# A change to a kernel

A Trainium2 kernel in raw Bass. Each change is traced through the code before it is run; then its result is given, and at the end why.

## The inputs

From the reference program:

~~~python
D_MODEL = 1024
BATCH = 1
SEQ = 512
DEPTH = 1
DEC_BATCH = 8
DEC_SEQ = 4
PAST_LEN = 4096
PAGE_SIZE = 128
HEAD_DIM = D_MODEL // 16
NSA_HEADS = 6
NSA_KV_HEADS = 2
NSA_GROUP = NSA_HEADS // NSA_KV_HEADS
NSA_WIDTH = NSA_HEADS * HEAD_DIM
NSA_KV_WIDTH = NSA_KV_HEADS * HEAD_DIM
CMP_BLOCK = 32
CMP_STRIDE = 16
CMP_HIDDEN = 2 * HEAD_DIM
SLC_BLOCK = 64
SLC_TOP = 8
NSA_WINDOW = 512
FORCE_SCORE = 1.0e4
DIL_PAIRS = ((128, 1), (512, 4), (2048, 16))
DIL_HEADS_PER_PAIR = 2
DIL_HEADS = DIL_HEADS_PER_PAIR * len(DIL_PAIRS)
DIL_WIDTH = DIL_HEADS * HEAD_DIM
POOL_WINDOWS = (2, 4, 8, 16)
POOL_WIDTH = D_MODEL // 4
POOL_GROUP_WIDTH = POOL_WIDTH // len(POOL_WINDOWS)
POOL_BUF = max(POOL_WINDOWS) - 1
MIX_WIDTH = NSA_WIDTH + DIL_WIDTH + POOL_WIDTH
IN_SPLITS = (NSA_WIDTH, 6 * NSA_KV_WIDTH, 3 * NSA_HEADS, 3 * DIL_WIDTH, POOL_WIDTH)
IN_COLS = sum(IN_SPLITS)
D_FF = 2816
Q_BLOCK = 128
NORM_EPS = 1e-6
SCALE = HEAD_DIM ** -0.5
~~~

The reference program's inputs, by name, type and shape:

~~~text
x_prompt: float32 [1, 512, 1024]
x_sample: float32 [8, 4, 1024]
cache_cmp_kv: float32 [1, 320, 128, 2, 2, 64]
cache_slc_kv: float32 [1, 320, 128, 2, 2, 64]
cache_win_kv: float32 [1, 8, 512, 2, 2, 64]
cache_dil0_kv: float32 [1, 8, 128, 2, 2, 64]
cache_dil1_kv: float32 [1, 8, 512, 2, 2, 64]
cache_dil2_kv: float32 [1, 8, 2048, 2, 2, 64]
state_pool: float32 [1, 8, 15, 256]
page_table: int32 [8, 32]
w_in: float32 [1, 1024, 2578]
w_out: float32 [1, 1024, 1024]
norm_gain: float32 [1, 3, 1024]
qk_gain: float32 [1, 6, 64]
ffn_in: float32 [1, 2, 1024, 5632]
ffn_out: float32 [1, 2, 2816, 1024]
cmp_w1: float32 [1, 2, 2048, 128]
cmp_b1: float32 [1, 2, 128]
cmp_w2: float32 [1, 2, 128, 64]
pool_w: float32 [1, 4, 64, 64]
pool_scale: float32 [1, 256]
~~~

## The kernel

This version passes the check below. Parts that the changes do not touch are left out, as marked.

~~~python
from contextlib import ExitStack
import numpy as np
import concourse.bass as bass
from concourse import mybir
F32 = mybir.dt.float32
F32R = mybir.dt.float32r
I32 = mybir.dt.int32
U32 = mybir.dt.uint32
ALU = mybir.AluOpType
ACT = mybir.ActivationFunctionType
AX = mybir.AxisListType
P = 128
D = 1024
KD = D // P
TP, NB, TS = 512, 8, 4
NS = NB * TS
T = TP + NS
HALF = T // 2
# ... lines 19 to 25 left out
COLS = 2578
SLOT = BCH * P
RING = 4
# ... lines 29 to 58 left out
CL, CN = const_layout()
# ... lines 60 to 120 left out
def build(nc, I, O):
    ctx = ExitStack()
    with ctx:
# ... lines 124 to 128 left out
        FLOATS = dict(XT=KD * T, H=KD * T, BIG=5 * COLS, WR=2 * RING * SLOT, QTR=11 * TP, CKT=NB * 256, CV=NB * 2 * P,
                      VV=5 * 640, CO=CN, GB=4 * HALF)
# ... lines 131 to 139 left out
        XT = put("XT", [P, KD, T], "XT")
        HN = put("HN", [P, KD * T], "H")
        HNH = put("HNH", [P, KD, T], "H", dt=F32R)
        BIG = put("BIG", [P, 5 * COLS], "BIG")
        HIDH = put("HIDH", [P, BCH, T], "BIG", dt=F32R)
        HIDL = put("HIDL", [P, BCH, T], "BIG", BCH * T, dt=F32R)
        WR = put("WR", [P, 2 * RING * SLOT], "WR")
        WLO = put("WLO", [P, RING, SLOT], "WR", dt=F32R)
        WHI = put("WHI", [P, RING, SLOT], "WR", RING * SLOT, dt=F32R)
        QTR = put("QTR", [P, 11 * TP], "QTR")
        HNL = put("HNL", [P, KD, T], "QTR", dt=F32R)
        HNS = put("HNS", [P, KD, P], "QTR", KD * T, dt=F32R)
        CKT = put("CKT", [P, NB, 256], "CKT")
        CV = put("CV", [P, NB, 2, P], "CV")
        VV = put("VV", [P, 5, 640], "VV")
        CO = put("CO", [P, CN], "CO")
        GB = put("GB", [P, 2, 2, HALF], "GB")
# ... lines 157 to 174 left out
        QN = sb("QN", [P, 11, NS])
# ... lines 176 to 179 left out
        PS = ctx.enter_context(nc.psum_tensor("PS", [P, 8, 512], F32))
        HNk = HN[:, :].rearrange("p (k t) -> p k t", k=KD)
        MIXT = HNk
        MIXH, MIXL = HNL, HNH
        PROJ = BIG[:, :].rearrange("p (t c) -> p t c", t=5)
        QT = QTR[:, :].rearrange("p (m t) -> p m t", m=11)
        RAW = WR[:, 0:RING * SLOT].rearrange("p (s n) -> p s n", s=RING)
        HNF = QTR[:, 0:KD * T].rearrange("p (k t) -> p k t", k=KD)
        HIDF = BIG[:, BCH * T:2 * BCH * T].rearrange("p (n t) -> p n t", n=BCH)
# ... lines 189 to 191 left out
        ident, ones = const("ident"), const("ones")
        eps = const("eps")
        RB = GB[:, 0, :, :]
        SQ, SQA = GB[:, 0, :, :], GB[:, 1, :, :]
        ld = {n: sem("ld_" + n) for n in ("const", "cw1", "small", "x", "page", "cw1b", "pieces")}
        d_ch = sem("dve_chain")
        g_rows = [sem("g_rows0"), sem("g_rows1")]
        ix = sem("page_index_steps")
        cw_parts = sem("cw1_parts")
        x_tr, x_ev = sem("x_tr"), sem("x_ev")
# ... lines 202 to 206 left out
        rs = [{n: sem(f"rms{r}_{n}") for n in ("sq", "sum", "root", "f", "hi", "lo")} for r in range(3)]
# ... lines 208 to 217 left out
        sc = {n: sem("sc_" + n) for n in ("gx", "gm", "s", "mx", "mt", "dg", "bc", "sub", "exp", "sum", "den",
# ... lines 219 to 224 left out
        wo_ev = sem("wo_ev")
        mx = {n: sem("mix_" + n) for n in ("hi", "lo")}
        y_tr, y_ev, y_out = sem("y_tr"), sem("y_ev"), sem("y_out")
# ... lines 228 to 234 stand in the diff
        CHUNK = 2 * 2 * 2 * PCW
        PTX = [put(f"PT{n}", [P, 2, 2, 2, PCW], r, at + n % 2 * CHUNK, dt=F32R)
               for n, (r, at) in enumerate((("BIG", 8192), ("BIG", 8192), ("H", 0), ("H", 0)))]
        HIDC = BIG[:, 12320:12832].rearrange("p (u n) -> p u n", u=2)
# ... lines 239 to 245 stand in the diff
        QP = VV[:, :, :].rearrange("p a b -> p (a b)")[:, 0:5 * 384].rearrange("p (t g h d) -> p t g h d", t=5, g=3, h=2)
        SQT = GB[:, :, :, :].rearrange("p a b c -> p (a b c)")
        CW1B = WR[:, 0:4096].rearrange("p (v c e) -> p v c e", v=2, c=16)
        PCS = HN[0:32, 0:4096]
        o = 8192
        UT = WR[:, o:o + 1056].rearrange("p (c t) -> p c t", c=2)
        UTS = WR[:, o + 1056:o + 1360].rearrange("p (c b t) -> p c b t", c=2, b=NB)
        PTC = WR[:, o + 1360:o + 2384].rearrange("p (v s n) -> p v s n", v=2, s=8)
        HRW = WR[0:63, 4096 + 3208:4096 + 3464]
        HIDP = WR[:, o + 2384:o + 2512].rearrange("p (q n) -> p q n", q=4)
        PST = WR[0:120, o + 2512:o + 2768]
        CKTP = WR[:, o + 2768:o + 2800]
        CVPZ = WR[:, o + 2800:o + 2928]
        CVP = CVPZ[0:31, :]
        CKP = WR[0:31, o + 2928:o + 3056]
        T1 = BIG[:, 6400:7456].rearrange("p (c t) -> p c t", c=2)
        T2 = BIG[:, 7456:8512].rearrange("p (c t) -> p c t", c=2)
        T1S = BIG[:, 8512:8816].rearrange("p (c b t) -> p c b t", c=2, b=NB)
        T2S = BIG[:, 8816:9120].rearrange("p (c b t) -> p c b t", c=2, b=NB)
        DL = BIG[:, 9120:10144].rearrange("p (c t) -> p c t", c=2)
        DLS = BIG[:, 10144:10208].rearrange("p (c b t) -> p c b t", c=2, b=NB)
        PHD = BIG[:, 10208:10240].rearrange("p (c t) -> p c t", c=2)
        CKPS = BIG[0:31, 10240:10368]
        SB = BIG[:, 0:4608].rearrange("p (u b n) -> p u b n", u=3, b=3)
        PTS = BIG[:, 4608:6144].rearrange("p (u n) -> p u n", u=3)
        SC = BIG[:, 12032:12800].rearrange("p (h n) -> p h n", h=6)
        SS = SM[:, 0:110].rearrange("p (t n) -> p t n", t=5)
        QZ = put("QZ", [P, 2, 12, P], "CKT")
# ... lines 274 to 280 left out
        def tile_rows(tt):
            return P if tt < QT_TILES else NS
        def tok(tt):
            return slice(tt * P, tt * P + tile_rows(tt))
# ... lines 285 to 301 left out
        KV = [WR[:, 0:TS * KVT], BIG[:, 0:TS * KVT]]
        VVf = VV[:, :, :].rearrange("p a b -> p (a b)")
        GBf = GB[:, :, :, :].rearrange("p a b c -> p (a b c)")
        KWIN = [BIG[:, 8704:9728], WR[:, 8704:9728]]
        KDL1 = [BIG[:, 9728:10752], WR[:, 9728:10752]]
        KDL2 = [BIG[:, 10752:11776], VVf[:, 0:1024]]
        KDL0 = [BIG[:, 11776:12032], VVf[:, 1024:1280]]
# ... lines 309 to 311 left out
        DEC = put("DEC", [P, 9280], "QTR")
# ... lines 313 to 325 left out
        CS = WR[:, 4096:8192]
# ... lines 327 to 333 left out
        GX = CS[0:NS, 1994:2570].rearrange("p (c n) -> p c n", c=3)
# ... lines 335 to 345 left out
        for b in range(NB + 1):
            names = [("T", b, x) for x in range(1 if b else 0, 4)] if b < NB else []
            names += [("EW", b - 1), ("ED", b - 1)] if b else []
            names += [("T", b, x) for x in range(4, 8)] if b < NB else []
            names += [("F", b - 1)] if b else []
            names += [("EA", b)] if b < NB else []
            names += [("T", b + 1, 0)] if b + 1 < NB else []
# ... lines 353 to 361 left out
        def windows(V, link, u, a, b_, dl, n0, n, head):
            src, dst = u, a
            for step, w in enumerate((2, 4, 8, 16)):
# ... lines 365 to 370 left out
                if head:
                    hd = const("pool_head")[r, c * 16:(c + 1) * 16]
                    link(V.tensor_tensor(PHD[r, c, :], dst[r, c, n0:n0 + 16], hd, ALU.mult))
                    V.tensor_tensor(dl[r, c, 0:16], PHD[r, c, :], u[r, c, n0:n0 + 16], ALU.subtract)
# ... lines 375 to 378 left out
                if head:
                    link(V.tensor_tensor(d, dst[r, c][..., m:n], pw.to_broadcast([HD, n - m]), ALU.mult))
                    ins = V.tensor_tensor(d, d, u[r, c][..., m:n], ALU.subtract)
                else:
                    ins = V.scalar_tensor_tensor(d, dst[r, c][..., m:n], pw, u[r, c][..., m:n], ALU.mult, ALU.subtract)
# ... lines 384 to 386 left out
            return ins
        @block.sync
        def _(sp):
# ... lines 390 to 400 stand in the diff
                src = I["ffn_in"][0, f].rearrange("(k p) n -> p k n", p=P)
                for gs in range(2):
                    sl = (first + gs) % RING
# ... lines 404 to 407 left out
            def ffn_loads(f):
                for blk in range(2):
# ... lines 410 to 427 left out
                    src = I["ffn_out"][0, f].rearrange("(k p) n -> p k n", p=P)[:, blk * BCH:(blk + 1) * BCH, :]
# ... lines 429 to 434 left out
            w_in = I["w_in"][0].rearrange("(k p) n -> p k n", p=P)
# ... lines 436 to 450 left out
            sp.dma_start(PST, I["state_pool"][0].rearrange("b t c -> (b t) c")).then_inc(ld["pieces"], 16)
            sp.dma_start(PCS, cmp_p.rearrange("(p s) c -> p (s c)", s=16)).then_inc(ld["pieces"], 16)
            sp.dma_start(CW1B, I["cmp_w1"][0].rearrange("v (c p) e -> p v c e", p=P)).then_inc(ld["cw1b"], 16)
            def states():
# ... lines 455 to 457 left out
                yield O["cmp_s"].rearrange("a b t x h d -> (a b t) (x h d)"), PROJ[0:NS, 4, C_CMP:C_CMP + 256]
                yield u_p, PROJ[P - 15:P, 3, C_U:C_U + 256]
                yield u_s[:, 11:15, :], PROJ[0:NS, 4, C_U:C_U + 256]
                for name, c in (("slc", C_SLCK), ("win", C_WINK)):
                    yield flat(name + "_p")[0].rearrange("(t p) c -> p t c", p=P), PROJ[:, 0:4, c:c + 256]
                yield O["slc_s"].rearrange("a b t x h d -> (a b t) (x h d)"), PROJ[0:NS, 4, C_SLCK:C_SLCK + 256]
                yield flat("win_s")[:, 508:512, :], PROJ[0:NS, 4, C_WINK:C_WINK + 256]
                for g, (w, _) in enumerate(WDIL):
                    n = min(w, TP) // P
                    for x, c in enumerate((C_KB + g * P, C_VB + g * P)):
                        yield (flat(f"dil{g}_p")[0].rearrange("(t p) c -> p t c", p=P)[:, :, x * P:(x + 1) * P],
                               PROJ[:, 4 - n:4, c:c + P])
                        yield flat(f"dil{g}_s")[:, w - TS:w, x * P:(x + 1) * P], PROJ[0:NS, 4, c:c + P]
# ... lines 471 to 478 left out
            def load_wd(b):
                x = b % 2
                sp.dma_start(KWIN[x], I["cache_win_kv"][0, b].rearrange("(p j) x h d -> p (j x h d)", j=4))\
                    .then_inc(ld_wd[x], 16)
                sp.dma_start(KDL0[x], I["cache_dil0_kv"][0, b].rearrange("p x h d -> p (x h d)")).then_inc(ld_wd[x], 16)
                sp.dma_start(KDL1[x], I["cache_dil1_kv"][0, b].rearrange("(p j) x h d -> p (j x h d)", j=4))\
                    .then_inc(ld_wd[x], 16)
                sp.dma_start(KDL2[x], I["cache_dil2_kv"][0, b].rearrange("(p j) x h d -> p j (x h d)", j=16)[:, 0:4, :])\
# ... lines 487 to 499 left out
            sp.dma_start(MASK, I["consts"][:, CN:CN + MASK_COLS]).then_inc(ld_mask, 16)
# ... lines 501 to 506 left out
            w_out = I["w_out"][0].rearrange("(k p) n -> p k n", p=P)
# ... lines 508 to 514 left out
            for tt in range(5):
                R = tile_rows(tt)
                sp.wait_ge(y_ev, 2 * (tt + 1))
                dst = O["y_p"][0, tt * P:(tt + 1) * P, :] if tt < 4 else O["y_s"].rearrange("b t n -> (b t) n")
                sp.dma_start(dst, YO[0:R, tt, :]).then_inc(y_out, 16)
# ... lines 520 to 522 left out
        @block.gpsimd
        def _(pool):
            cmp_rows = I["cache_cmp_kv"][0].rearrange("n (r s) x h d -> (n r) (s x h d)", s=16)
            slc_rows = I["cache_slc_kv"][0].rearrange("n (r s) x h d -> (n r) (s x h d)", s=4)
# ... lines 527 to 533 stand in the diff
                    pool.indirect_dma_start(PB[b % 2][:, half, :], None, cmp_rows,
                                            bass.IndirectOffsetOnAxis(ap=IXC[:, half, b:b + 1], axis=0))\
                        .then_inc(g_rows[b % 2], 16)
            pieces = []
            copied = 0
            for name, src, w in (("dil2_s", "cache_dil2_kv", 2048), ("dil1_s", "cache_dil1_kv", 512),
                                 ("win_s", "cache_win_kv", 512), ("dil0_s", "cache_dil0_kv", 128)):
                for b in range(NB):
                    pieces.append((O[name][0, b].rearrange("t x h d -> t (x h d)")[0:w - TS, :],
                                   I[src][0, b].rearrange("t x h d -> t (x h d)")[TS:w, :], copied))
                    copied += w - TS
            pieces.append((O["pool_s"][0][:, 0:15 - TS], I["state_pool"][0][:, TS:15], copied))
# ... lines 546 to 592 left out
            pool.sem_inc(sa["zero"], 1)
            load_slc(1)
            for b in range(2, NB):
                pool.wait_ge(sa["pva"], b - 1)
# ... lines 597 to 615 stand in the diff
                pe.wait_ge(rs[r]["sq"], 1)
# ... lines 617 to 625 stand in the diff
                    pe.wait_ge(g_rows[b % 2], 32 * (b // 2 + 1))
                if X >= 2:
                    pe.wait_ge(ev_dve, 2 * (X - 2) + p + 1)
                for j in range(2):
                    c = (4 * q + 2 * j + p) * 256 + kv * P
                    for half in range(2):
                        mm = pe.transpose(PS[:, 2 * (X % 2) + p, j * 256 + half * P:j * 256 + (half + 1) * P],
                                          PB[b % 2][:, half, c:c + P], ident)
                mm.then_inc(t_done, 1)
# ... lines 635 to 640 stand in the diff
                for x in range(4):
                    j, c = x // 2, x % 2
                    w = 8 * c + 2 * q + j
                    hi, lo = CW1H[:, kv, w, :], CW1L[kv][:, w, :]
                    pe.matmul(out, hi, pt[:, 0, j, :, c:c + 256], start=(q == 0 and x == 0), stop=False)
                    pe.matmul(out, hi, pt[:, 1, j, :, c:c + 256], start=False, stop=False)
                    mm = pe.matmul(out, lo, pt[:, 0, j, :, c:c + 256], start=False, stop=(q == 3 and x == 3))
                    if x == 3:
                        mm.then_inc(m_done, 1)
                    if x in after:
# ... lines 651 to 666 stand in the diff
            for X in range(NCH):
                after = {}
                if X + 2 < NCH:
                    after = {2 * p + 1: (lambda X=X, p=p: turn_pieces(X + 2, p)) for p in range(2)}
                elif X == NCH - 1:
# ... lines 672 to 677 stand in the diff
            def three(out, a, b, first, last):
                pe.matmul(out, a[0], b[0], start=first, stop=False)
                pe.matmul(out, a[0], b[1], start=False, stop=False)
# ... lines 681 to 735 left out
            for b in range(NB):
                for ct in range(2):
                    n = 2 * b + ct
                    mm = pe.transpose(PS[:, (2, 3, 6, 7)[n // 4], (n % 4) * P:(n % 4 + 1) * P], CK[:, n * P:(n + 1) * P],
                                      ident)
            mm.then_inc(ck_t, 1)
            def token_sums():
# ... lines 743 to 745 left out
                for tt in range(4):
# ... lines 747 to 749 left out
                mm.then_inc(rs[1]["sum"], 1)
            for c in range(NCG):
# ... lines 752 to 755 left out
                for tt in range(5):
# ... lines 757 to 777 left out
                    if tt == 4:
# ... lines 779 to 787 left out
            for m in range(ITEMS):
# ... lines 789 to 791 left out
                for tt in range(5):
                    R = tile_rows(tt)
                    src = QP[0:R, tt, m, :, :].rearrange("p h d -> p (h d)") if m < 3 else \
                        PROJ[0:R, tt, pcol[m]:pcol[m] + P]
                    dst = PS[:, 2 * (m % 4), tt * P:(tt + 1) * P] if tt < 4 else PS[:, 2 * (m % 4) + 1, 0:NS]
                    mm = pe.transpose(dst, src, ident[0:R, 0:R])
# ... lines 798 to 800 left out
            pe.wait_ge(ld["pieces"], 32)
            for c in range(2):
                mm = pe.transpose(PS[:, 4, c * P:c * P + 120], PST[:, c * P:(c + 1) * P], ident[0:120, 0:120])
            mm.then_inc(po["st"], 1)
            for kv in range(2):
                for s in range(16):
                    c = s * 256 + kv * P
                    mm = pe.transpose(PS[:, kv, s * 32:(s + 1) * 32], PCS[:, c:c + P], ident[0:32, 0:32])
                mm.then_inc(pc["tr"], 1)
            pe.wait_ge(sc["gx"], 1)
            for c in range(3):
                mm = pe.matmul(PS[:, 6 + c // 2, c % 2 * 192:(c % 2 + 1) * 192], ones[0:NS, :], GX[:, c, :],
# ... lines 813 to 815 left out
            for ct in range(2):
                for b in range(NB):
                    c = ct * 192 + b * 24
                    mm = pe.matmul(PS[:, 5, c:c + 24], CKT[:, b, ct * P:(ct + 1) * P], QA[:, b, :], start=True, stop=True)
            mm.then_inc(sc["s"], 1)
            def rows_max():
                pe.wait_ge(sc["mx"], 1)
                for n in range(2):
                    mm = pe.transpose(PS[0:96, 5, n * P:(n + 1) * P], MXC[:, n * 96:(n + 1) * 96], ident)
# ... lines 825 to 830 left out
            def spread_sum():
                pe.wait_ge(sc["sum"], 1)
                pe.matmul(PS[:, 7, 0:192], ones, SUC, start=True, stop=True).then_inc(sc["den"], 1)
            def importance():
                pe.wait_ge(sc["im"], 1)
                for ct in range(2):
                    mm = pe.transpose(PS[0:64, 5, ct * P:(ct + 1) * P], IMT[:, ct, :], ident)
                mm.then_inc(sc["imt"], 1)
                for b in range(NB):
                    for ct in range(2):
                        mm = pe.matmul(PS[:, 6, b * 24:(b + 1) * 24], CV[:, b, ct, :], ECM[:, ct, b * 24:(b + 1) * 24],
# ... lines 842 to 848 stand in the diff
                    for s in range(8):
                        mm = pe.matmul(PS[0:63, 2, kv * P:(kv + 1) * P], PTC[:, kv, s, c:c + 63],
                                       CW1B[:, kv, 8 * c + s, :], start=(c == 0 and s == 0), stop=(c == 1 and s == 7))
# ... lines 852 to 856 left out
            for kv in range(2):
                mm = pe.transpose(PS[:, 2, 256 + 64 * kv:256 + 64 * kv + 63], HRW[:, kv * P:(kv + 1) * P],
                                  ident[0:63, 0:63])
# ... lines 860 to 868 left out
            for c in range(2):
                for q in range(2):
                    r = slice(q * HD, (q + 1) * HD)
                    pe.matmul(PS[r, c, 0:TP], PW[r, c, :], DL[r, c, :], start=True, stop=True)
                    mm = pe.matmul(PS[r, 4, c * NS:(c + 1) * NS], PW[r, c, :],
# ... lines 874 to 876 left out
            pe.transpose(PS[0:SEL7, 7, 0:64], ROWS.rearrange("p s r -> p (s r)"), ident[0:64, 0:64]).then_inc(sc["turn"], 1)
            pe.wait_ge(pc["n"], 1)
            pe.transpose(PS[:, 2, 0:31], CKP, ident[0:31, 0:31]).then_inc(pc["t"], 1)
# ... lines 880 to 904 left out
            def turn(u, x):
# ... lines 906 to 909 left out
                if U["nsa"] and x == 2:
                    pe.wait_ge(pa["cp"], U["i"] + 1)
                    pe.transpose(PS[:, 3 + B % 2, 0:P], SC[:, U["hq"], :], ident).then_inc(pa["t"], 1)
                    return
                pe.wait_ge(pa["p"], U["s0"] + x + 1)
                for y in range(U["i"] + 1 - U["br"][x]["j0"]):
                    mm = pe.transpose(PS[:, 3 + B % 2, y * P:(y + 1) * P], SB[:, u % 3, x, y * P:(y + 1) * P], ident)
# ... lines 917 to 959 left out
                turns(("T", b, x), tiles, w)
            def scores(b, x):
                kt = KTB[(NGR * b + x) % 3]
                pe.wait_ge(sa["copied"], TURN["T", b, x] + 1)
# ... lines 964 to 1081 left out
            for tt in range(5):
                R = tile_rows(tt)
                for hf in range(2):
                    x = 2 * tt + hf
                    if x >= 4:
                        pe.wait_ge(y_ev, x - 3)
                    for k in range(4):
                        mm = pe.transpose(PS[0:R, x % 4, k * P:(k + 1) * P], XT[:, 4 * hf + k, tok(tt)], ident)
                    mm.then_inc(y_tr, 1)
        @block.scalar
        def _(act):
            act.dma_start(NG[:, :, :], I["norm_gain"][0].rearrange("r (k p) -> p r k", p=P)).then_inc(ld["small"], 16)
            act.dma_start(QG[:, :, :].rearrange("p a d -> p (a d)"),
                          I["qk_gain"].rearrange("l a d -> l (a d)").to_broadcast([P, 6 * HD])).then_inc(ld["small"], 16)
            act.dma_start(PT8[:, :], I["page_table"]).then_inc(ld["small"], 16)
            act.dma_start(B1[:, :], I["cmp_b1"][0].rearrange("v e -> e v")).then_inc(ld["small"], 16)
            act.dma_start(W2[:, :, :], I["cmp_w2"][0].rearrange("v e d -> e v d")).then_inc(ld["small"], 16)
            for q in range(2):
# ... lines 1100 to 1106 stand in the diff
                act.activation(WHI[:, sl, 0:n], RAW[:, sl, 0:n], ACT.Copy).then_inc(w_hi, 1)
            def evac_hi(X, p):
                act.wait_ge(t_done, 2 * X + p + 1)
                if X >= 4:
                    act.wait_ge(m_done, X - 3)
                for h in range(2):
                    last = act.activation(PTX[X % 4][p * HD:(p + 1) * HD, 0, :, h, 0:256],
                                          PS[h * HD:(h + 1) * HD, 2 * (X % 2) + p, :].rearrange("p (j n) -> p j n", j=2),
                                          ACT.Copy)
# ... lines 1116 to 1121 stand in the diff
                               bias=B1[:, n % 2:n % 2 + 1]).then_inc(silu_done, 1)
            def rms(r):
                if r == 0:
# ... lines 1125 to 1140 stand in the diff
                    rms(0)
                if X % 4 == 3:
                    silu(X // 4)
            def parts(r):
                for hf in range(2):
                    t = slice(hf * HALF, (hf + 1) * HALF)
                    for k in range(KD):
                        act.wait_ge(rs[r]["f"], hf * KD + k + 1)
                        act.activation(HNH[:, k, t], HNF[:, k, t], ACT.Copy).then_inc(rs[r]["hi"], 1)
            def ffn(f, after):
                for blk in range(2):
                    L0 = L_FFN[f] + blk * L_BLOCK
                    e0 = blk * (BCH + KD)
                    def chunk(m, it, step, nxt):
# ... lines 1155 to 1159 left out
                        act.activation(GB[:, e % 2, :, :], PS[:, 4 * (e % 2):4 * (e % 2) + 2, 0:HALF], ACT.Silu)\
# ... lines 1161 to 1163 left out
                        act.activation(HIDH[:, row, :], HIDF[:, row, :], ACT.Copy).then_inc(ff[f]["hi"], 1)
# ... lines 1165 to 1169 left out
                    for oc in range(KD):
# ... lines 1171 to 1174 left out
                        elif after:
                            lead(LO + oc + 2, after)
# ... lines 1177 to 1179 left out
                        if f == 0 and blk == 1:
                            act.wait_ge(rs[1]["f"], oc + 1)
                            act.activation(HNH[:, oc, 0:TP], HNF[:, oc, 0:TP], ACT.Copy)
                            act.activation(HNS[:, oc, 0:NS], HNF[:, oc, TP:T], ACT.Copy).then_inc(rs[1]["hi"], 1)
            parts(0)
            ffn(0, KH * CG)
            act.wait_ge(rs[1]["sum"], 1)
            act.activation(RT[:, 0:4], PS[:, 5, 0:4], ACT.Sqrt, bias=eps, scale=1.0 / D)
            act.activation(RT[0:2 * NS, 4:5], PS[0:2 * NS, 5, 4:5], ACT.Sqrt, bias=eps[0:2 * NS, :], scale=1.0 / D)\
# ... lines 1189 to 1193 left out
            for x in range(5 * NCG):
                c, tt = x // 5, x % 5
                R, n = tile_rows(tt), min(CG, COLS - c * CG)
                if tt == 0 and c + 1 < NCG:
# ... lines 1198 to 1201 left out
                rows = slice(0, P) if tt < 4 else slice(NS, 2 * NS)
                act.activation(PROJ[0:R, tt, c * CG:c * CG + n], PS[rows, x % 8, 0:n], ACT.Copy,
                               scale=RT[rows, tt:tt + 1]).then_inc(pj_ev, 1)
                for m, nh, off in due.get(x, []):
# ... lines 1206 to 1208 left out
                    act.activation(SS[0:NS, 4, ss], SS[0:NS, 4, ss], ACT.Sqrt, bias=eps[0:NS, :], scale=1.0 / HD)\
# ... lines 1210 to 1212 left out
            for m in range(ITEMS):
                act.wait_ge(qt_mm, m + 1)
                dst = QT[:, m, :] if m < IT_U else UT[:, m - IT_U, 16:528]
                act.activation(dst, PS[:, 2 * (m % 4), :], ACT.Copy).then_inc(qt_act, 1)
# ... lines 1217 to 1219 left out
            for rr, ts in both:
                for at, c, n in ((0, C_SLCV, P), (P, C_WINV, P), (256, C_VB, 384)):
                    act.activation(VV[0:rr, ts, at:at + n], PROJ[0:rr, ts, c:c + n], ACT.Copy).then_inc(qt_act, 1)
# ... lines 1223 to 1232 left out
            act.activation(HRW, PS[0:63, 2, 0:2 * P], ACT.Copy).then_inc(pc["rows"], 1)
# ... lines 1234 to 1241 left out
            for c in range(2):
                act.activation(MIXT[:, 6 + c, 0:TP], PS[:, c, :], ACT.Copy, scale=PSC[:, c:c + 1]).then_inc(po["ev"], 1)
# ... lines 1244 to 1258 left out
            def tevac(u):
                U = units[u]
                for x in range(3):
# ... lines 1262 to 1266 left out
                    act.activation(PTS[:, B % 3, 0:n], PS[:, 3 + B % 2, 0:n], ACT.Copy).then_inc(pa["tev"], 1)
# ... lines 1268 to 1298 left out
            act.activation(VN[64:96, 3 * P:4 * P], new[:, 4 * P:5 * P], ACT.Copy).then_inc(sa["vn"], 1)
            for b in range(NB + 1):
# ... lines 1301 to 1317 left out
                if b:
                    act.wait_ge(sa["pvb"], b)
                    act.wait_ge(sa["rib"], b)
                    act.activation(OEB[0:24, 0:P], PS[0:24, 7, 0:P], ACT.Copy, scale=RIB[0:24, :])
                    act.activation(OEB[32:40, :], PS[32:40, 7, P:4 * P], ACT.Copy, scale=RIB[32:40, :])\
# ... lines 1323 to 1334 left out
                if b < NB:
# ... lines 1336 to 1344 left out
                    for t in range(TS):
                        r = slice(32 * t, 32 * t + 6)
                        last = act.activation(OEA[r, :], PS[r, 6, t * P:(t + 1) * P], ACT.Copy, scale=RIA[r, :])
# ... lines 1348 to 1353 left out
            for k in range(KD):
                act.activation(MIXH[:, k, :], MIXT[:, k, :], ACT.Copy).then_inc(mx["hi"], 1)
# ... lines 1356 to 1360 left out
            for x in range(1, 10, 2):
# ... lines 1362 to 1364 left out
                act.activation(YO[0:R, x // 2, 512:1024], PS[0:R, x % 4, :], ACT.Copy).then_inc(y_ev, 1)
        @block.vector
        def _(dve):
            n_link = [0]
            def link(ins):
                n_link[0] += 1
# ... lines 1371 to 1386 stand in the diff
                    link(V.tensor_tensor(SQA, x, x, ALU.mult))
                    return
                link(V.tensor_tensor(SQ, x, x, ALU.mult))
                ins = V.tensor_tensor(SQA, SQA, SQ, ALU.add)
                if k < KD - 1:
                    link(ins)
                else:
                    ins.then_inc(rs[r]["sq"], 1)
# ... lines 1395 to 1401 stand in the diff
                V.tensor_tensor(WLO[:, sl, 0:n], RAW[:, sl, 0:n], WHI[:, sl, 0:n].bitcast(F32), ALU.subtract)\
                    .then_inc(w_lo, 1)
            def evac_lo(X, p):
                dve.wait_ge(ev_act, 2 * X + p + 1)
                for h in range(2):
                    pt = PTX[X % 4][p * HD:(p + 1) * HD, :, :, h, 0:256]
                    src = PS[h * HD:(h + 1) * HD, 2 * (X % 2) + p, :].rearrange("p (j n) -> p j n", j=2)
                    last = V.tensor_tensor(pt[:, 1], src, pt[:, 0].bitcast(F32), ALU.subtract)
                last.then_inc(ev_dve, 1)
            CKb = CK.rearrange("p (b c n) -> p b c n", b=NB, c=2)
            def rows_out(n):
# ... lines 1413 to 1422 stand in the diff
                for p in range(2):
                    evac_lo(X, p)
            for X in range(NCH):
# ... lines 1426 to 1431 stand in the diff
                    remain(0, KD * P)
                    remain(1, KD * P)
                    inverse()
# ... lines 1435 to 1447 left out
            def hn(r):
                if r:
                    dve.wait_ge(rs[r]["root"], 1)
                else:
                    V.memset(HNS[:, :, 2 * NS:P].bitcast(F32), 0.0)
                for hf in range(2):
# ... lines 1454 to 1456 left out
                    for k in range(KD + 1):
                        if k < KD:
                            V.scalar_tensor_tensor(HNF[:, k, t], XT[:, k, t], NG[:, r, k:k + 1], RB[:, hf, :],
                                                   ALU.mult, ALU.mult).then_inc(rs[r]["f"], 1)
                        if k:
                            dve.wait_ge(rs[r]["hi"], hf * KD + k)
                            V.tensor_tensor(HNL[:, k - 1, t], HNF[:, k - 1, t], HNH[:, k - 1, t].bitcast(F32),
                                            ALU.subtract).then_inc(rs[r]["lo"], 1)
            def ffn(f, after):
                for blk in range(2):
                    L0 = L_FFN[f] + blk * L_BLOCK
                    e0 = blk * (BCH + KD)
                    def hid_lo(m, it, step):
# ... lines 1470 to 1472 left out
                        V.tensor_tensor(HIDL[:, row, :], HIDF[:, row, :], HIDH[:, row, :].bitcast(F32), ALU.subtract)\
                            .then_inc(ff[f]["lo"], 1)
                    def chunk(m, it, step, nxt):
# ... lines 1476 to 1481 left out
                        V.tensor_tensor(HIDF[:, row, :].rearrange("p a (h t) -> p (a h) t", h=2), GB[:, e % 2, :, :],
# ... lines 1483 to 1489 left out
                    for oc in range(KD):
# ... lines 1491 to 1495 left out
                        elif after:
                            remain(LO + oc + 2, after)
                        dve.wait_ge(w_used, LO + oc + 1)
                        x = XT[:, oc, :].rearrange("p (h t) -> p h t", h=2)
# ... lines 1500 to 1505 left out
                        if f == 0 and blk == 1:
                            dve.wait_ge(ff[f]["free"], 2 + eo + oc + 1)
                            V.tensor_scalar(HNF[:, oc, :], XT[:, oc, :], NG[:, 1, oc:oc + 1], None, ALU.mult)\
                                .then_inc(rs[1]["f"], 1)
                            square(1, oc)
                            dve.wait_ge(rs[1]["hi"], oc + 1)
                            V.tensor_tensor(HNS[:, oc, NS:2 * NS], HNF[:, oc, TP:T], HNS[:, oc, 0:NS].bitcast(F32),
                                            ALU.subtract)
# ... lines 1514 to 1519 stand in the diff
            for n in range(4):
                last = V.tensor_copy(CKT[:, 2 * n:2 * n + 2, :],
                                     PS[:, (2, 3, 6, 7)[n], :].rearrange("p (b c) -> p b c", b=2))
# ... lines 1523 to 1525 left out
            V.reciprocal(RT[0:2 * NS, 4:5], RT[0:2 * NS, 4:5]).then_inc(rs[1]["root"], 1)
            dve.wait_ge(rs[1]["root"], 2)
            def low_rows(c):
                n = min(CG, COLS - c * CG)
                dve.wait_ge(pj_ev, 5 * c + 5)
                pj = PROJ[0:NS, 4, c * CG:c * CG + n]
                V.scalar_tensor_tensor(pj, PS[0:NS, (5 * c + 4) % 8, 0:n], RT[0:NS, 4:5], pj, ALU.mult, ALU.add)\
                    .then_inc(pj_lo, 1)
            def squares_of(n):
# ... lines 1535 to 1539 left out
                for R, ts in ((P, (0, 2)), (P, (2, 4)), (NS, (4, 5))):
# ... lines 1541 to 1546 left out
                    if R == NS:
# ... lines 1548 to 1550 left out
            def scale_by(n):
                c, nh, g, off = SECTIONS[n]
                dve.wait_ge(hn_rt, n + 1)
                for R, ts, nt in ((P, slice(0, 4), 4), (NS, slice(4, 5), 1)):
# ... lines 1555 to 1580 left out
            for m in range(ITEMS):
                dve.wait_ge(qt_mm, m + 1)
                dst = QN[:, m, :] if m < IT_U else UTS[:, m - IT_U, :, 15:19]
                src = PS[:, 2 * (m % 4) + 1, 0:NS]
# ... lines 1585 to 1630 left out
            V.tensor_scalar(DGC[:, 1, :], ident[0:96, 0:96], MXR[:, 1:2], None, ALU.mult).then_inc(sc["dg"], 1)
# ... lines 1632 to 1635 left out
            V.tensor_tensor(SUC, ECM[:, 0, :], ECM[:, 1, :], ALU.add).then_inc(sc["sum"], 1)
# ... lines 1637 to 1675 left out
            def cmp_scores(i):
# ... lines 1677 to 1683 left out
                V.tensor_tensor(s, s, CMX.unsqueeze(2).to_broadcast([P, 6, 31]), ALU.subtract).then_inc(pa["cnb"], 1)
# ... lines 1685 to 1766 left out
            def pack(b, t):
                dve.wait_ge(ld_kv[b % 2][t], 32 * (b // 2 + 1))
                if b or t >= 2:
                    bb, tt = (b, t - 2) if t >= 2 else (b - 1, t + 2)
                    dve.wait_ge(sa["turn"], TURN["T", bb, tt] + 1)
# ... lines 1772 to 1868 left out
SMALL = 16 * 8
# ... lines 1870 to 1899 left out
~~~

## The check

Each version is built for the chip and then run in the instruction-level simulator with its race detector on. The run must end, and the outputs must be finite and agree with the reference within bounds. A version can fail by a data race, a semaphore race, a deadlock, NaN or inf, wrong values, a read of memory that it has not written, or a refusal by the build. The simulator fills memory that was never written with NaN and refuses most reads of bytes that still belong to an earlier tile.

## Change 1, to the kernel above

~~~diff
--- before.py
+++ after.py
@@ -228,7 +228,10 @@
         cpy = sem("state_copies")
         pj_lo = sem("pj_low_rows")
         block = ctx.enter_context(nc.Block())
-        XIN = BIG[:, 0:5 * D].rearrange("p (t n) -> p t n", t=5)
+        XIN = [WR[:, 10240:11264], QTR[:, 4608:5632], VV[:, :, :].rearrange("p a b -> p (a b)")[:, 2176:3200],
+               CV[:, 4:8, :, :].rearrange("p b c n -> p (b c n)"), GB[:, :, :, :].rearrange("p a b c -> p (a b c)")[:, 0:D]]
+        X_AT = lambda i: 5 + 2 * i
+        x_bank = lambda i: 6 + X_AT(i) // 4 % 2
         PB = [t[:, 0:8192].rearrange("p (h n) -> p h n", h=2) for t in (WR, BIG)]
         YO = BIG[:, 0:5 * D].rearrange("p (t n) -> p t n", t=5)
         PCW = 258
@@ -239,7 +242,8 @@
         CW1H = put("CW1H", [P, 2, 16, P], "QTR", dt=F32R)
         CW1L = [put("CW1L0", [P, 16, P], "WR", 8192, dt=F32R), put("CW1L1", [P, 16, P], "CKT", dt=F32R)]
         NCH = 8 * NB
-        CW1 = HN[:, 0:4096].rearrange("p (v c e) -> p v c e", v=2, c=16)
+        CW1 = [t.rearrange("p (c e) -> p c e", c=16)
+               for t in (HN[:, 0:2048], CKT[:, :, :].rearrange("p b n -> p (b n)"))]
         SELP = QTR[0:NPG, 4096:4096 + 2 * P].rearrange("p (s m) -> p s m", s=2)
         CK = VV[:, :, :].rearrange("p a b -> p (a b)")[:, 0:2048]
         CKS = CKT[:, :, :].rearrange("p b n -> p (b n)")
@@ -390,11 +394,14 @@
             sp.dma_start(PTI[:, :], I["page_table"].rearrange("b n -> n b")).then_inc(ld["page"], 16)
             sp.dma_start(SELP, I["selp"].rearrange("p (s m) -> p s m", s=2)).then_inc(ld["page"], 16)
             sp.dma_start(RIP[:, :], I["rip"]).then_inc(ld["page"], 16)
-            sp.dma_start(XIN[:, 0:4, :], I["x_prompt"][0].rearrange("(t p) n -> p t n", p=P)).then_inc(ld["x"], 16)
-            sp.dma_start(XIN[0:NS, 4, :], I["x_sample"].rearrange("b t n -> (b t) n")).then_inc(ld["x"], 16)
-            sp.dma_start(ident, I["consts"][:, 0:P]).then_inc(ld["x"], 16)
-            sp.wait_ge(ld["x"], 48)
-            sp.dma_start(CW1, I["cmp_w1"][0].rearrange("v (c p) e -> p v c e", p=P)).then_inc(ld["cw1"], 16)
+            sp.dma_start(ident, I["consts"][:, 0:P]).then_inc(ld["page"], 16)
+            w1 = I["cmp_w1"][0].rearrange("v (c p) e -> v p c e", p=P)
+            sp.dma_start(CW1[0], w1[0]).then_inc(ld["cw1"], 16)
+            sp.wait_ge(g_rows[0], 32)
+            sp.dma_start(CW1[1], w1[1]).then_inc(ld["cw1b"], 16)
+            for t in range(4):
+                sp.dma_start(XIN[t], I["x_prompt"][0, t * P:(t + 1) * P, :]).then_inc(ld["x"], 16)
+            sp.dma_start(XIN[4][0:NS, :], I["x_sample"].rearrange("b t n -> (b t) n")).then_inc(ld["x"], 16)
             sp.dma_start(CO[:, P:CN], I["consts"][:, P:CN]).then_inc(ld["const"], 16)
             sp.wait_ge(t_done, 16 * (NB - 1))
             def chunk_loads(f, first, c, used):
@@ -527,7 +534,7 @@
             pool.wait_ge(ix, 3)
             for b in range(NB):
                 if b == 1:
-                    pool.wait_ge(x_ev, KD + 1)
+                    pool.wait_ge(g_rows[0], 32)
                 if b >= 2:
                     pool.wait_ge(t_done, 16 * (b - 1))
                 for half in range(2):
@@ -597,19 +604,25 @@
                 load_slc(b)
         @block.tensor
         def _(pe):
-            pe.wait_ge(ld["page"], 48)
+            pe.wait_ge(ld["page"], 64)
             pe.wait_ge(ix, 1)
             for s in range(2):
                 mm = pe.matmul(PS[:, 7, s * NB:(s + 1) * NB], SELP[:, s, :], PTF[:, :], start=True, stop=True)
             mm.then_inc(ix, 1)
-            pe.wait_ge(ld["x"], 48)
-            for k in range(KD):
-                if k >= 6:
-                    pe.wait_ge(x_ev, k - 5)
-                for tt in range(4):
-                    pe.transpose(PS[:, k % 6, tt * P:(tt + 1) * P], XIN[:, tt, k * P:(k + 1) * P], ident)
-                pe.transpose(PS[:, 6, k * NS:(k + 1) * NS], XIN[0:NS, 4, k * P:(k + 1) * P], ident[0:NS, 0:NS])\
-                    .then_inc(x_tr, 1)
+            def turn_x(i):
+                if i == 0:
+                    pe.wait_ge(ld["x"], 80)
+                else:
+                    pe.wait_ge(x_ev, i)
+                bank = x_bank(i)
+                if i < KD:
+                    for t in range(4):
+                        mm = pe.transpose(PS[:, bank, t * P:(t + 1) * P], XIN[t][:, i * P:(i + 1) * P], ident)
+                else:
+                    for k in range(KD):
+                        mm = pe.transpose(PS[:, bank, k * NS:(k + 1) * NS], XIN[4][0:NS, k * P:(k + 1) * P],
+                                          ident[0:NS, 0:NS])
+                mm.then_inc(x_tr, 1)
             def rms(r):
                 if r == 0:
                     pe.wait_ge(ld["const"], 16)
@@ -617,9 +630,7 @@
                 for hf in range(2):
                     mm = pe.matmul(PS[:, hf, 0:HALF], ones, SQA[:, hf, :], start=True, stop=True)
                 mm.then_inc(rs[r]["sum"], 1)
-            pe.wait_ge(x_ev, KD + 1)
             pe.wait_ge(ix, 3)
-            pe.wait_ge(ld["small"], SMALL)
             def turn_pieces(X, p):
                 b, kv, q = X // 8, X // 4 % 2, X % 4
                 if X % 8 == 0 and p == 0:
@@ -635,6 +646,8 @@
             def hidden(X, after):
                 n, kv, q, pt = X // 4, X // 4 % 2, X % 4, PTX[X % 4]
                 pe.wait_ge(ev_dve, 2 * (X + 1))
+                if X in (0, 4):
+                    pe.wait_ge(cw_parts, 2 + X // 2)
                 if q == 0 and n >= 2:
                     pe.wait_ge(silu_done, n - 1)
                 out = PS[:, 4 + n % 2, :].rearrange("p (h m) -> p h m", h=2)
@@ -651,16 +664,20 @@
                         after[x]()
             def second(n):
                 kv = n % 2
+                if n == 0:
+                    pe.wait_ge(ld["small"], SMALL)
                 pe.wait_ge(silu_done, n + 1)
                 if n >= 2:
                     pe.wait_ge(w_copied, n - 1)
+                turned = sum(X_AT(i) < 4 * n + 4 for i in range(KD + 1))
+                if turned:
+                    pe.wait_ge(x_ev, turned)
                 for ct in range(2):
                     for h in range(2):
                         c = (ct * 2 + h) * HD
                         mm = pe.matmul(PS[:, 6 + n % 2, c:c + HD], HIDC[:, h, ct * P:(ct + 1) * P], W2[:, kv, :],
                                        start=True, stop=True)
                 mm.then_inc(w_done, 1)
-            pe.wait_ge(cw_parts, 3)
             for X in range(2):
                 for p in range(2):
                     turn_pieces(X, p)
@@ -672,6 +689,9 @@
                     after = {0: lambda: rms(0)}
                 if X >= 4 and X % 4 == 0:
                     after[2] = lambda X=X: second(X // 4 - 1)
+                for i in range(KD + 1):
+                    if X == X_AT(i):
+                        after[0] = lambda i=i: turn_x(i)
                 hidden(X, after)
             second(2 * NB - 1)
             pe.wait_ge(w_copied, 2 * NB)
@@ -842,7 +862,7 @@
                                        start=(ct == 0), stop=(ct == 1))
                 mm.then_inc(sc["pv"], 1)
             rows_max()
-            pe.wait_ge(ld["cw1b"], 16)
+            pe.wait_ge(ld["cw1b"], 32)
             pe.wait_ge(pc["ev"], 2)
             for kv in range(2):
                 for c in range(2):
@@ -1100,7 +1120,6 @@
                 act.dma_start(PW[q * HD:(q + 1) * HD, :, :],
                               I["pool_w"][0].rearrange("(c q) i e -> q i c e", q=2)[q]).then_inc(ld["small"], 16)
             act.dma_start(PSC[:, :], I["pool_scale"][0].rearrange("(c p) -> p c", p=P)).then_inc(ld["small"], 16)
-            act.wait_ge(ld["small"], SMALL)
             def lead(L, n, it=0, step=0, shift=0):
                 sl = L % RING
                 act.wait_ge(landed[sl], it * (4 * step) + 16 * (L // RING + 1))
@@ -1116,6 +1135,8 @@
                 last.then_inc(ev_act, 1)
             def silu(n):
                 act.wait_ge(m_done, 4 * (n + 1))
+                if n == 0:
+                    act.wait_ge(ld["small"], SMALL)
                 if n:
                     act.wait_ge(w_done, n)
                 act.activation(HIDC[:, :, 0:255], PS[:, 4 + n % 2, :].rearrange("p (h m) -> p h m", h=2)[:, :, 0:255], ACT.Silu,
@@ -1125,16 +1146,21 @@
                     act.wait_ge(ld["const"], 16)
                 act.wait_ge(rs[r]["sum"], 1)
                 act.activation(RB, PS[:, 0:2, 0:HALF], ACT.Sqrt, bias=eps, scale=1.0 / D).then_inc(rs[r]["root"], 1)
-            act.wait_ge(ld["cw1"], 16)
-            for v in range(2):
-                act.activation(CW1H[:, v, :, :], CW1[:, v, :, :], ACT.Copy).then_inc(cw_parts, 1)
+            def cw_hi(v):
+                act.wait_ge(ld["cw1b" if v else "cw1"], 16)
+                act.activation(CW1H[:, v, :, :], CW1[v], ACT.Copy).then_inc(cw_parts, 1)
+            cw_hi(0)
             for X in range(2):
                 for p in range(2):
                     evac_hi(X, p)
             for X in range(NCH):
+                if X == 0:
+                    act.wait_ge(cw_parts, 2)
                 if X + 2 < NCH:
                     for p in range(2):
                         evac_hi(X + 2, p)
+                    if X == 1:
+                        cw_hi(1)
                 elif X == NCH - 1:
                     lead(0, KD * P)
                     lead(1, KD * P)
@@ -1371,16 +1397,19 @@
                 ins.then_inc(d_ch, 1)
                 dve.wait_ge(d_ch, n_link[0])
             V = nc.vector
-            dve.wait_ge(ld["page"], 48)
+            dve.wait_ge(ld["page"], 64)
             V.tensor_copy(PTF[:, :], PTI[:, :]).then_inc(ix, 1)
             dve.wait_ge(ix, 2)
             V.tensor_scalar(IXC[:, :, :], PS[:, 7, 0:2 * NB].rearrange("p (s b) -> p s b", s=2), 8.0, RIP[:, 0:1],
                             ALU.mult, ALU.add).then_inc(ix, 1)
-            for k in range(KD):
-                dve.wait_ge(x_tr, k + 1)
-                V.tensor_copy(XT[:, k, 0:TP], PS[:, k % 6, :]).then_inc(x_ev, 1)
             V.memset(HIDC[:, :, 255:256], 0.0)
-            V.tensor_copy(XT[:, :, TP:T], PS[:, 6, 0:KD * NS].rearrange("p (k t) -> p k t", k=KD)).then_inc(x_ev, 1)
+            def x_copied(i):
+                dve.wait_ge(x_tr, i + 1)
+                if i < KD:
+                    V.tensor_copy(XT[:, i, 0:TP], PS[:, x_bank(i), :]).then_inc(x_ev, 1)
+                else:
+                    V.tensor_copy(XT[:, :, TP:T], PS[:, x_bank(i), 0:KD * NS].rearrange("p (k t) -> p k t", k=KD))\
+                        .then_inc(x_ev, 1)
             def square(r, k):
                 x = XT[:, k, :].rearrange("p (h t) -> p h t", h=2)
                 if k == 0:
@@ -1395,7 +1424,6 @@
             def inverse():
                 dve.wait_ge(rs[0]["root"], 1)
                 link(V.reciprocal(RB, RB))
-            dve.wait_ge(ld["small"], SMALL)
             def remain(L, n, it=0, step=0):
                 sl = L % RING
                 dve.wait_ge(w_hi, it * step + (L + 1))
@@ -1413,10 +1441,12 @@
                 dve.wait_ge(w_done, n + 1)
                 dst = CV[:, n // 2, :, :] if n % 2 else CKb[:, n // 2, :, :]
                 V.tensor_copy(dst, PS[:, 6 + n % 2, 0:256].rearrange("p (c n) -> p c n", c=2)).then_inc(w_copied, 1)
+            def cw_lo(v):
+                dve.wait_ge(cw_parts, 2 * v + 1)
+                V.tensor_tensor(CW1L[v][:, :, :], CW1[v], CW1H[:, v, :, :].bitcast(F32), ALU.subtract)\
+                    .then_inc(cw_parts, 1)
+            cw_lo(0)
             dve.wait_ge(cw_parts, 2)
-            V.tensor_tensor(CW1L[0][:, :, :], CW1[:, 0, :, :], CW1H[:, 0, :, :].bitcast(F32), ALU.subtract)
-            V.tensor_tensor(CW1L[1][:, :, :], CW1[:, 1, :, :], CW1H[:, 1, :, :].bitcast(F32), ALU.subtract).then_inc(cw_parts, 1)
-            dve.wait_ge(cw_parts, 3)
             for pt in PTX:
                 V.memset(pt[:, :, :, :, 256:PCW].bitcast(F32), 0.0)
             for X in range(2):
@@ -1426,6 +1456,11 @@
                 if X + 2 < NCH:
                     for p in range(2):
                         evac_lo(X + 2, p)
+                if X == 1:
+                    cw_lo(1)
+                for i in range(KD + 1):
+                    if X == X_AT(i):
+                        x_copied(i)
                 if X % 2 and X >= NCH - 16:
                     square(0, (X + 16 - NCH) // 2)
                 if X == NCH - 1:
@@ -1514,6 +1549,7 @@
                             V.tensor_tensor(HNL[:, oc, 0:TP], HNF[:, oc, 0:TP], HNH[:, oc, 0:TP].bitcast(F32),
                                             ALU.subtract).then_inc(rs[1]["lo"], 1)
             dve.wait_ge(m_done, NCH)
+            dve.wait_ge(ld["small"], SMALL)
             hn(0)
             ffn(0, KH * CG)
             dve.wait_ge(ck_t, 1)
~~~

### Trace

1. Hunks in order.
 - XIN moves from BIG to five areas; X_AT and x_bank are new.
 - CW1 is split into HN 0:2048 and CKT.
 - SP: ident counts on ld["page"]. CW1[0] counts on ld["cw1"]. After g_rows[0]>=32, CW1[1] counts on ld["cw1b"] and five x loads count on ld["x"].
 - Pool: the b==1 wait changes from x_ev to g_rows[0].
 - PE: page is 64, turn_x replaces the loop at the start, hidden waits cw_parts, second waits small and x_ev, and the later cw1b wait is 32.
 - ACT: the small wait moves into silu(0), and cw_hi is split.
 - DVE: page is 64, x_copied runs at X_AT, cw_lo is split, and the small wait moves before hn(0).

2. Space for XIN. ld["x"] has four prompt loads and one sample load: 5*16 = 80, as turn_x(0) waits.
 - WR 10240:11264 ends at 2*4*11*128 = 11264. PB[0] ends at 8192 and CW1L0 covers 8192:10240, so it is disjoint.
 - QTR 4608:5632 ends at 11*512. CW1H ends at 4096 and SELP at 4352.
 - VV 2176:3200 fits in 3200, and CK ends at 2048.
 - CV[4:8] is 1024 floats. GB 0:1024 fits in 1088.

3. Do later writers reach XIN before PE has read it? CV[:,4] is first written by rows_out(9), long after X=21. `square` touches GB from X=48. HNS (QTR 4352:5376) is set in hn(0) after m_done 64. WHI over WR 10240.. comes from lead at X=63. DVE waits x_tr 9 in iteration 21, and PE passes X=21 before all of these. Closed.

4. CW1[0] and PTX. CHUNK = 8*258 = 2064, so PTX[2] is H 0:2064 and overlays CW1[0]; PTX[3] starts at 2064 and misses it. ACT writes PTX[0] and PTX[1] (BIG 8192..12320) first, then waits cw_parts 2 at X==0 before evac_hi(2). DVE also waits cw_parts 2 before its memsets. Value 2 needs cw_hi(0) and cw_lo(0) complete, which are the two readers of CW1[0]. Closed.

5. CW1[1] and CW1L[1] both are CKT 0:2048. `V.tensor_tensor(CW1L[v]..., CW1[v], CW1H..., SUBTRACT)` is elementwise at identical addresses, and a two-tensor op never splits its range across ports, by the Trainium skill's VectorE page. ACT's read completes at cw_parts 3, on which cw_lo(1) waits. Increments are 1 (ACT), 2 (DVE), 3 (ACT after waiting 2), 4 (DVE after waiting 3), so no value can be met by another increment. PE waits 2 at X=0 and 4 at X=4, the first kv=1 chunk. Closed.

6. Could this chain stall? ACT at X=1 does evac_hi(3), needing t_done 8 from PE's hidden(1), which needs ev_dve 4 from the first DVE loop. Then cw_hi(1) waits cw1b 16, whose load waits only for the first gather. DVE's cw_lo(1) follows evac_lo(3). PE reaches X=4 without kv=1 weights. No cycle.

7. Semaphore reuse. cw1b takes 16 from CW1[1] and 16 from the later CW1B load. The second is issued after SP waits t_done 112, which lies far beyond PE's X=4, itself behind cw_parts 4 and so behind ACT's cw1b wait. The later PE wait is 32. SP and Pool wait g_rows[0]>=32; the b=2 gathers are issued after t_done 16, which follows PE's own wait for 32, so they cannot supply it. Page: PTI, SELP, RIP, ident = 64.

8. Banks. X_AT = 5,7,9,...,21. Banks are 7,7,6,6,7,7,6,6,7. `second(n)` writes 6+n%2 at X=4n+4.
 - X=5: bank 7 held the index matmul; DVE's read ends in ix 3, waited by PE.
 - X=8: second(1) writes bank 7 with turned = 2 (5 and 7), so x_ev 2 covers both copies.
 - X=12: turned = 4. X=16: 6. X=20: 8. X=24: 9. Each covers its bank's copies.
 - Between pieces in one bank, turn_x(i) waits x_ev i.

9. Does turn_x(2) at X=9 overwrite bank 6 before rows_out(0) has read second(0)? The wait is x_ev 2, given in DVE iteration 7. The call sites of rows_out are left out. second(0) runs at PE X=4, and a rows_out(0) in DVE iterations 4 to 7 precedes x_copied(1) on that strict FIFO, so x_ev 2 follows it. The same holds for turn_x(4) at X=13 with x_ev 4 and rows_out(1). Printed lines show no fault; the placement remains the one unseen point.

10. Key clashes in `after`: X_AT values are odd and at most 21, giving keys 1, 3 and the new 0. second uses key 2 at even X, and rms(0) uses key 0 at X=63. No overwrite.

11. Stall over x. DVE iteration 5 does evac_lo(7), fed by PE X=5 keys 1 and 3, then x_copied(0), fed by key 0 of the same X. PE X=7 needs x_ev 1 from iteration 5, and PE X=8 needs x_ev 2 from iteration 7, which itself needs PE X=7 only. The last, x_copied(8) in iteration 21, feeds second(5) at X=24. No cycle.

12. XT read after write on DVE: square begins at X=48. PE waited x_ev 9 at X=24 before w_done 6, which rows_out(5) waits on. Ordered by a semaphore.

13. Removed waits. B1 is first read in silu(0), behind SMALL; W2 in second(0), behind SMALL; NG in hn(0), behind DVE's new wait. Eight loads give 128. HIDC column 255 is memset before DVE's evac_lo, which PE's ev_dve waits follow. Pool's lost x_ev wait guarded BIG against XIN, which is no longer there; PB[1] ends at 8192, below PTX[0].

14. Operands. Transposes are F32 SBUF to PSUM, at most 512 columns. `w1[v]` is p c e, matching CW1[v]. DVE reads PSUM once per copy. All legal.

15. The riskiest new access is turn_x(2) into bank 6, closed by x_ev 2 behind rows_out(0) in DVE order. No fault follows from the printed lines, so the forecast is a pass.

Verdict before the run: it passes the check (chance of passing: 85 in 100).

### Result

The version passed the check. It also gave the right result on a Trainium2 chip.

## Why change 1 passed

A near version failed with a semaphore race:

~~~text
SemaphoreRace: SP (I-84) increments semaphore 101:ld_cw1 from 16 to 32 and is not ordered after Activation (I-8887)'s wait for it >= 16, which can be met by SP (I-82) (incremented it to 16) and also by this update: on hardware the wait may pass after either.
~~~

From that version to this one:

~~~diff
--- before.py
+++ after.py
@@ -399,5 +399,5 @@
             sp.dma_start(CW1[0], w1[0]).then_inc(ld["cw1"], 16)
             sp.wait_ge(g_rows[0], 32)
-            sp.dma_start(CW1[1], w1[1]).then_inc(ld["cw1"], 16)
+            sp.dma_start(CW1[1], w1[1]).then_inc(ld["cw1b"], 16)
             for t in range(4):
                 sp.dma_start(XIN[t], I["x_prompt"][0, t * P:(t + 1) * P, :]).then_inc(ld["x"], 16)
@@ -863,5 +863,5 @@
                 mm.then_inc(sc["pv"], 1)
             rows_max()
-            pe.wait_ge(ld["cw1b"], 16)
+            pe.wait_ge(ld["cw1b"], 32)
             pe.wait_ge(pc["ev"], 2)
             for kv in range(2):
@@ -1148,5 +1148,5 @@
                 act.activation(RB, PS[:, 0:2, 0:HALF], ACT.Sqrt, bias=eps, scale=1.0 / D).then_inc(rs[r]["root"], 1)
             def cw_hi(v):
-                act.wait_ge(ld["cw1"], 16 * (v + 1))
+                act.wait_ge(ld["cw1b" if v else "cw1"], 16)
                 act.activation(CW1H[:, v, :, :], CW1[v], ACT.Copy).then_inc(cw_parts, 1)
             cw_hi(0)
~~~

The most fragile point is that two CW1 halves are loaded, and Activation waits for each. In the near version both loads add to `ld["cw1"]`. The second is held only by `sp.wait_ge(g_rows[0], 32)`, which says nothing about Activation having passed its wait for 16, nor about the first load having landed. The message names this: I-84 raises the count from 16 to 32, unordered with I-8887's wait for 16, which I-82 should meet. The checker's rule, stated in the message, is that such a wait may pass after either update. The Trainium skill's DMA page gives a chip reason: engines finish separately, so two DMAs in flight on one semaphore can mix partial counts.

Here CW1[1] counts on `ld["cw1b"]`, and `cw_hi` waits for 16 on `ld["cw1b" if v else "cw1"]`. The later CW1B load adds to `cw1b` too, but SP issues it after `sp.wait_ge(t_done, 16 * (NB - 1))`, 112. PE gets there only after `hidden(4)` has waited for `cw_parts` 4. That value needs `cw_hi(1)`, hence Activation's wait for 16. So the reuse is ordered, and PE's total is 32.

In banks 6 and 7, `second` cannot overwrite an uncopied x block, because it waits for `x_ev` counts 2, 4, 6, 8, 9. The other direction, `turn_x` over a result of `second`, rests on the `rows_out` calls, which are left out.

The trace in hindsight. The forecast was right. Step 7 decided it: the second `cw1b` increment comes behind t_done 112 and so behind Activation's wait.

Steps 3 and 12 are false in one number: "`square` touches GB from X=48" and "square begins at X=48". The test `X % 2 and X >= NCH - 16` first holds at 49. Step 3 also misplaces WHI: `lead(0, ...)` and `lead(1, ...)` at X=63 write in slots 0 and 1, and these writes end at WR 8064. WR 10240 onwards lies in slot 3, which a later `lead` writes, so the conclusion stands.

Step 7 supports SP's `g_rows[0]` wait with "PE's own wait for 32". That is enough: it puts the b=2 gathers after the increments that SP's wait counts. What also orders SP's wait itself before the b=2 gathers is `cw_parts` 4: t_done 16 comes in `hidden(5)`, after `hidden(4)`, which needs SP's CW1[1] load.

Step 9 rested on left-out `rows_out` call sites; the pass reported no race there. Its range "4 to 7" is one too long: the printed loop body has no `rows_out` before `x_copied`, so a call in iteration 7 would follow x_copied(1), and only iterations 4 to 6 would serve.

To carry over. When one load is split into two on a semaphore, check that the second increment is ordered after the consumer's wait for the first, or after the increments which that wait counts; if the second half moves to a semaphore used later, check that later increment the same way and recount its final wait.
